# A change to a kernel

A Trainium2 kernel in raw Bass. Each change is traced through the code before it is run; then its result is given, and at the end why.

## The inputs

From the reference program:

~~~python
D_MODEL = 1024
BATCH = 1
SEQ = 256
DEPTH = 1
DEC_BATCH = 8
DEC_SEQ = 1
PAST_LEN = 1024
PAGE_SIZE = 128
SSM_EXPAND = 2
D_INNER = SSM_EXPAND * D_MODEL
SSM_HEAD_DIM = 64
SSM_HEADS = D_INNER // SSM_HEAD_DIM
SSM_GROUPS = 4
SSM_HEADS_PER_GROUP = SSM_HEADS // SSM_GROUPS
D_STATE = 128
CONV_WIDTH = 4
CONV_DIM = D_INNER + 2 * SSM_GROUPS * D_STATE
SSD_CHUNK = 128
ATTN_HEAD_DIM = 64
HEADS_PER_DIL_GROUP = 4
DIL_GROUPS = ((128, 1), (512, 4), (2048, 16))
N_ATTN_HEADS = HEADS_PER_DIL_GROUP * len(DIL_GROUPS)
ATTN_WIDTH = N_ATTN_HEADS * ATTN_HEAD_DIM
ATTN_OUT_WIDTH = HEADS_PER_DIL_GROUP * ATTN_HEAD_DIM
PROJ_SIZES = (D_INNER, CONV_DIM, SSM_HEADS, ATTN_WIDTH, ATTN_WIDTH, ATTN_WIDTH, D_MODEL, D_MODEL)
D_IN_PROJ = D_INNER + CONV_DIM + SSM_HEADS + 3 * ATTN_WIDTH + 2 * D_MODEL
N_EXPERTS = 32
TOP_K = 4
D_FF = D_MODEL
SWIGLU_LIMIT = 7.0
SWIGLU_ALPHA = 1.702
MOE_BLOCK = 128
ALPHA = (2.0 * DEPTH) ** 0.25
BETA = (8.0 * DEPTH) ** -0.25
~~~

The reference program's inputs, by name, type and shape:

~~~text
x_prompt: float32 [1, 256, 1024]
x_sample: float32 [8, 1, 1024]
state_ssm: float32 [1, 8, 32, 64, 128]
state_conv: float32 [1, 8, 3, 3072]
cache_kv_w128: float32 [1, 8, 128, 2, 4, 64]
cache_kv_w512: float32 [1, 8, 512, 2, 4, 64]
cache_kv_w2048: float32 [1, 8, 2048, 2, 4, 64]
w_in: float32 [1, 1024, 9504]
conv_w: float32 [1, 4, 3072]
conv_b: float32 [1, 3072]
dt_bias: float32 [1, 32]
a_log: float32 [1, 32]
d_skip: float32 [1, 32]
ssm_norm_g: float32 [1, 2048]
w_out_ssm: float32 [1, 2048, 1024]
w_out_attn: float32 [1, 256, 1024]
w_out: float32 [1, 1024, 1024]
ln1_g: float32 [1, 1024]
ln1_b: float32 [1, 1024]
w_router: float32 [1, 1024, 32]
b_router: float32 [1, 32]
w_gate_up: float32 [1, 32, 1024, 2048]
b_gate_up: float32 [1, 32, 2048]
w_down: float32 [1, 32, 1024, 1024]
b_down: float32 [1, 32, 1024]
ln2_g: float32 [1, 1024]
ln2_b: float32 [1, 1024]
~~~

## The kernel

This version passes the check below. Parts that the changes do not touch are left out, as marked.

~~~python
from contextlib import ExitStack
import numpy as np
import concourse.bass as bass
from concourse import mybir
F32 = mybir.dt.float32
F32R = mybir.dt.float32r
I32 = mybir.dt.int32
U32 = mybir.dt.uint32
ALU = mybir.AluOpType
ACT = mybir.ActivationFunctionType
X = mybir.AxisListType.X
P = 128
D = 1024
KT = D // P
TP, TS = 256, 8
T = TP + TS
INNER, HEADS, HP, NST, GROUPS = 2048, 32, 64, 128, 4
# ... lines 18 to 20 left out
ZT, XT, QT, GT = 16, 24, 18, 16
# ... lines 22 to 34 left out
NE, TOPK, FF = 32, 4, 1024
LIMIT, SW_ALPHA = 7.0, 1.702
BLK = 64
# ... lines 38 to 43 left out
N_SSM, N_ATT, N_OUT = 8, 1, 4
HSN = 2
GU_CH, DN_CH = 4, 2
SLOTS = 6
PAIR = GU_CH + DN_CH
NQ, QW = 4, 32
def bc(ap, shape):
    return ap.broadcast_to(shape)
def build(nc, x_prompt, x_sample, state_ssm, state_conv, cache_kv_w128, cache_kv_w512, cache_kv_w2048, w_in,
# ... lines 53 to 61 left out
    def S(name):
        if name not in sems:
            sems[name] = keep.enter_context(nc.semaphore(name))
        return sems[name]
# ... lines 66 to 68 left out
        def then(self, ins):
            self.n = self.n + 1
            ins.then_inc(self.sem, 1)
            self.eng.wait_ge(self.sem, self.n)
    with keep:
        def sb(stack, name, shape, dt=F32):
            return stack.enter_context(nc.sbuf_tensor(name, shape, dt))
        psum = keep.enter_context(nc.psum_tensor("psum", [P, 8, 512], F32))
        bank = [psum[:, i, :] for i in range(8)]
# ... lines 78 to 87 left out
        def stage(name):
            return S(next(s for s, names in STAGES.items() if name in names))
        def reached(name):
            s, names = next((s, names) for s, names in STAGES.items() if name in names)
            return S(s), names.index(name) + 1
        ident = sb(keep, "ident", [P, P])
        ones = sb(keep, "ones", [P, P])
        later = sb(keep, "later", [P, P])
        iota64 = sb(keep, "iota64", [P, BLK])
# ... lines 97 to 117 left out
        SM, XB = 0, 912
        QK = XB + XT * T
        ZA = QK + QT * T
        SA = ZA + ZT * T
# ... lines 122 to 132 left out
        qkv = place(QK, "qkv", [P, QT, T])
        zz = place(ZA, "zz", [P, ZT, T])
        gates = place(SA, "gates", [P, GT, T])
        xh = place(XX, "xh", [P, KT, T], F32R)
        xl = place(XX + KT * T, "xl", [P, KT, T], F32R)
        stsum = place(QK + 3936, "stsum", [P, XT, TS])
        stprod = place(QK + 4128, "stprod", [P, XT, TS, CW - 1])
        x_tok = place(ZA, "x_tok", [P, 3, D])
        wdt = place(QK + 1024, "wdt", [P, KT, HEADS])
        wdt_h = place(QK + 1280, "wdt_h", [P, KT, HEADS], F32R)
        wdt_l = place(QK + 1536, "wdt_l", [P, KT, HEADS], F32R)
        tail = place(QK, "tail", [11, XT, P])
        cs = place(QK + 12 * T, "cs", [P, XT, 32])
# ... lines 146 to 167 left out
        rstd = place(HA + 6208, "rstd", [P, GROUPS, T])
# ... lines 169 to 179 left out
        qk = place(QK, "qk", [P, 2, 3, 256])
        pj = place(QK + 1536, "pj", [P, TS, 3, QW])
        sown = place(QK + 2304, "sown", [P, 2, 256])
        own_head = place(QK + 2816, "own_head", [P, NQ])
        own_token = place(QK + 2824, "own_token", [P, NQ])
# ... lines 185 to 195 left out
        wmh = place(HA, "wmh", [P, 4, CH])
        wmx = place(XX, "wmx", [P, 2, CH])
        moe = ExitStack()
# ... lines 199 to 209 stand in the diff
        gate = sb(moe, "gate", [P, 3, TOPK])
        gsum = sb(moe, "gsum", [P, 3])
        pick = sb(moe, "pick", [P, 3, TOPK, NE])
        pick2 = sb(moe, "pick2", [P, 3, TOPK, NE])
        mask = sb(moe, "mask", [P, 3, NE])
        gm = sb(moe, "gm", [P, 3, NE])
        gmT = sb(moe, "gmT", [NE, T])
        strict = sb(moe, "strict", [P, P])
# ... lines 218 to 220 left out
        spare64 = sb(moe, "spare64", [P, NE])
        first64 = sb(moe, "first64", [P, NE])
        fold = sb(moe, "fold", [P, NE])
        lpart = sb(moe, "lpart", [P, T])
# ... lines 225 to 230 stand in the diff
        tab = sb(moe, "tab", [1, MAX_BLK + 5], I32)
        lnst = sb(moe, "lnst", [P, 3, 16])
        oneh = sb(moe, "oneh", [P, 3, BLK])
        ohg = sb(moe, "ohg", [P, 3, 2, BLK])
# ... lines 235 to 238 left out
        gsam = sb(moe, "gsam", [P, BLK])
# ... lines 240 to 245 left out
        ysamp = sb(moe, "ysamp", [TS, D])
        yjunk = sb(moe, "yjunk", [TS, D])
        sums = sb(moe, "sums", [TS, 8])
        x1T = [xres[:, t, 0:KT * r].rearrange("p (k i) -> p k i", k=KT) for t, r in ((0, P), (1, P), (2, TS))]
        part_cols = (slice(0, P), slice(P + TS, T), slice(P, P + TS))
# ... lines 251 to 282 left out
        def moe_slot(m):
            at = m % SLOTS
            two = (whm[:, 0:2, :], wmh[:, 0:2, :], wmh[:, 2:4, :], wmx[:, :, :], wnat[:, 0:2, :], wnat[:, 2:4, :])[at]
# ... lines 286 to 294 left out
        def _(sp):
# ... lines 296 to 363 left out
            def native(i):
                if i < RING:
                    sp.wait_ge(S("tile_done"), 2 * (N_PROJ - RING + i) + 2)
                else:
                    sp.wait_ge(S("native_used"), i - RING + 1)
                dst = wnat[:, native_slot(i), :]
                if i < N_SSM:
                    pair, half = divmod(i, 2)
# ... lines 372 to 409 left out
            for m in range(10):
                if m == 4:
# ... lines 412 to 414 left out
                    sp.wait_ge(S("native_used"), N_SSM + 1)
                elif m == 5:
                    sp.wait_ge(S("native_used"), N_SSM + 3)
# ... lines 418 to 421 left out
                elif m < 8:
# ... lines 423 to 451 left out
            for t in range(2):
                for half in range(2):
                    cols = slice(512 * half, 512 * half + 512)
                    sp.wait_ge(S("y_ready"), 2 * t + half + 1)
                    sp.dma_start(y_prompt[0, t * P:(t + 1) * P, cols], x1[:, t, cols]).then_inc(S("y_out"), 16)
            sp.wait_ge(S("y_out"), 64)
        @block.gpsimd
        def _(pool):
            own = Chain(pool, "pool_chain")
            g = nc.gpsimd
            g.memset(ones[:, :], 1.0).then_inc(stage("ones_ready"), 1)
            g.memset(step64[:, :], float(BLK)).then_inc(S("pool_z"), 1)
# ... lines 464 to 468 left out
            with nc.allow_non_contiguous_dma(reason="32 words"):
# ... lines 470 to 473 left out
            g.affine_select(out=later[:, :], in_=later[:, :], compare_op=ALU.is_ge, fill=0.0, base=0,
                            pattern=[[1, P]], channel_multiplier=-1).then_inc(S("consts_ready"), 1)
            g.iota(iota64[:, :], [[1, BLK]], base=1, channel_multiplier=0,
                   allow_small_or_imprecise_dtypes=True).then_inc(S("consts_ready"), 1)
            def c_tile(gi):
                pool.wait_ge(S("cexp_done"), gi + 1)
                ct = xbc[:, C0 + gi, P:2 * P].unsqueeze(1)
                g.tensor_tensor(ctile[:, :, :], ctile[:, :, :], bc(ct, [P, HPG, P]), ALU.mult).then_inc(
                    S("ctile_ready"), 1)
            for gi in range(GROUPS):
                c_tile(gi)
            for gi in range(GROUPS):
# ... lines 486 to 489 left out
            pool.wait_ge(S("yz_ready"), GROUPS + 1)
            for blk, base in enumerate((0, P, 0)):
                g.iota(reli[:, blk * P:(blk + 1) * P], [[-1, P]], base=base,
                       channel_multiplier=1).then_inc(S("rel_ready"), 1)
            pool.wait_ge(S("pssm_out"), 16 * GROUPS)
            g.iota(sback[:, :], [[-1, P]], base=P, channel_multiplier=0,
                   allow_small_or_imprecise_dtypes=True).then_inc(S("rel_ready"), 1)
# ... lines 497 to 502 stand in the diff
                    h = gi * HG + hg
                    g.tensor_scalar(pa[:, h, P:3 * P], pa[:, h, P:3 * P], ast[:, 7, 1, h:h + 1], None,
                                    ALU.mult).then_inc(S("pa_ready"), 1)
            for gi, (w, _) in enumerate(DIL):
                if w > TP:
                    dst = prompt_kv[gi][0, 0, 0:w - TP].rearrange("(p a) t h e -> p a (t h e)", p=P)
                    g.dma_start(dst, bc(zero[:, :].unsqueeze(1), [P, (w - TP) // P, 512])).then_inc(
                        S("zeros_out"), 16)
            pool.wait_ge(S("native_used"), N_SSM)
            g.memset(blkbase[:, :], 0.0).then_inc(S("pool_z"), 1)
            g.tensor_tensor(strict[:, :], later[:, :], ident[:, :], ALU.subtract).then_inc(S("ecol_ready"), 1)
            for dst, pattern, base in ((ecol[:, :], [[1, NE]], 0), (spare64[:, :], [[-BLK, NE]], BLK * (NE - 1)),
                                       (first64[:, :], [[BLK, NE]], 1),
                                       (limits[:, :, :].rearrange("p m e -> p (m e)"), [[BLK, TOPK], [0, NE]], BLK)):
                g.iota(dst, pattern, base=base, channel_multiplier=0,
                       allow_small_or_imprecise_dtypes=True).then_inc(S("ecol_ready"), 1)
            for n in range(MAX_OV):
                last = g.memset(ovc[0:1, n, :], float(n))
            last.then_inc(S("ecol_ready"), 1)
            g.iota(tabf[0:1, 0:MAX_BLK + 5], [[1, MAX_BLK + 5]], base=0, channel_multiplier=0,
                   allow_small_or_imprecise_dtypes=True).then_inc(S("ecol_ready"), 1)
# ... lines 524 to 526 left out
            def row_in_block(n, e):
                g.tensor_tensor(sl[:, :], slot[:, :, bass.ds(e, 1)].rearrange("p t e -> p (t e)"),
                                bc(blkbase[:, 0:1], [P, 3]), ALU.subtract).then_inc(S("sl_ready"), 1)
# ... lines 530 to 537 left out
            pool.wait_ge(*reached("slot_ready"))
# ... lines 539 to 544 left out
            with pool.Fori(1, nblk) as b:
# ... lines 546 to 550 left out
                pool.wait_ge(S("oneh_ready"), b + 1)
                row_in_block(b + 1, e2)
            rows_ = x1[0:TS, 2, :]
# ... lines 554 to 557 left out
            own.then(g.tensor_tensor(rows_, rows_, lnp[0:TS, 0, :], ALU.mult))
            g.tensor_tensor(rows_, rows_, lnp[0:TS, 1, :], ALU.add).then_inc(stage("ysamp_done"), 1)
# ... lines 560 to 562 left out
        def _(act):
# ... lines 564 to 601 left out
            def slot(m):
# ... lines 603 to 617 left out
                else:
                    a.activation(gates[:, m - G_AT, :], out, ACT.Sigmoid).then_inc(S("bank_free"), 1)
# ... lines 620 to 625 left out
            def tails_out(half):
                act.wait_ge(S("tail_psum"), 6 * half + 6)
# ... lines 628 to 635 left out
            for u in range(XT // 2):
                slot(2 * u)
                slot(2 * u + 1)
                if u == 0:
# ... lines 640 to 643 left out
                    a.activation(hcol[:, 2:3], hcol[:, 1:2], ACT.Exp).then_inc(S("dt_ln"), 1)
                if u == 1:
                    act.wait_ge(*reached("acum_ready"))
                    a.activation(dts[:, 4, 0:TP], dts[:, 4, 0:TP], ACT.Exp, scale=-1.0).then_inc(S("dt_exp"), 1)
                    a.activation(hcol[:, 4:5], acum[:, 1, P - 1:P], ACT.Exp).then_inc(S("dt_exp"), 1)
                    a.activation(dts[:, 7, 8:16], dts[:, 3, TP:T], ACT.Exp).then_inc(S("dt_exp"), 1)
# ... lines 650 to 671 left out
            def ssd_prepare(it):
# ... lines 673 to 679 left out
                if c == 1:
                    if gi:
                        act.wait_ge(S("ssd_y"), it - 1)
                    a.activation(ctile[:, :, :], lm, ACT.Exp).then_inc(S("cexp_done"), 1)
# ... lines 684 to 688 left out
                a.activation(lm, lm, ACT.Exp, scale=-1.0).then_inc(S("lexp_done"), 1)
# ... lines 690 to 719 left out
            act.wait_ge(S("ssd_y"), 2 * GROUPS)
            act.wait_ge(S("ssd_state"), 2 * GROUPS)
# ... lines 722 to 741 left out
            for gi in range(GROUPS):
                act.wait_ge(S("var_ready"), gi + 1)
                a.activation(rstd[:, gi, :], rstd[:, gi, :], ACT.Sqrt).then_inc(S("std_done"), 1)
            slot(68)
            slot(69)
            act.wait_ge(S("yz_ready"), GROUPS + 1)
# ... lines 748 to 751 left out
            slot(70)
            slot(71)
            act.wait_ge(*reached("qkvs_psum"))
            act.wait_ge(S("pssm_out"), 16 * GROUPS)
# ... lines 756 to 759 left out
            slot(72)
            slot(73)
# ... lines 762 to 781 left out
            for h in range(NH):
                act.wait_ge(S("amax_ready"), h + 1)
                a.activation(pa[:, h, 0:P], pa[:, h, 0:P], ACT.Exp, bias=ast[:, 1, 0, h:h + 1],
                             accum_out=ast[:, 2, 0, h:h + 1])
                a.activation(pa[:, h, P:3 * P], pa[:, h, P:3 * P], ACT.Exp, bias=ast[:, 1, 1, h:h + 1],
# ... lines 787 to 790 left out
            a.activation(ast[:, 5, :, :], ast[:, 5, :, :], ACT.Exp).then_inc(stage("aw_done"), 1)
# ... lines 792 to 810 left out
            a.activation(ss[:, :, :], ss[:, :, :], ACT.Exp).then_inc(stage("sexp_done"), 1)
# ... lines 812 to 814 left out
            a.activation(sst[:, 5, :], sst[:, 5, :], ACT.Exp).then_inc(stage("sw_done"), 1)
            act.wait_ge(*reached("pj_psum"))
            act.wait_ge(*reached("pj_clear"))
            for gi, (_, d) in enumerate(DIL):
# ... lines 819 to 821 left out
                             ACT.Copy).then_inc(S("pj_ready"), 1)
            act.wait_ge(S("oT_ready"), 3)
            act.wait_ge(S("kv_out"), 16 * 12)
            act.dma_start(xres[:, 0:2, :], x_prompt[0].rearrange("(t p) d -> p t d", p=P)).then_inc(S("xres_in"), 16)
# ... lines 826 to 833 stand in the diff
                act.wait_ge(S("var_ready"), GROUPS + nth + 1)
                a.activation(lnst[0:r, t, 14:15], lnst[0:r, t, 14:15], ACT.Sqrt).then_inc(S("std_done"), 1)
            deviation(2, 0)
            deviation(0, 1)
            act.wait_ge(S("x1T_psum"), 1)
            a.activation(x1T[2][:, :, :], bank[5][:, 0:KT * TS].rearrange("p (k i) -> p k i", k=KT), ACT.Copy).then_inc(
                S("x1T_ready"), 1)
            act.wait_ge(S("x1T_psum"), 2)
            a.activation(x1T[0][:, :, :], psum[:, 6:8, :].rearrange("p b (k i) -> p (b k) i", i=P), ACT.Copy).then_inc(
                S("x1T_ready"), 1)
            act.wait_ge(*reached("lpart0_psum"))
            a.activation(lpart[:, 0:P + TS], bank[4][:, 0:P + TS], ACT.Copy).then_inc(S("lpart_ready"), 1)
            deviation(1, 2)
            for half in range(2):
                act.wait_ge(S("x1T_psum"), 3 + half)
                a.activation(x1T[1][:, 4 * half:4 * half + 4, :], bank[half].rearrange("p (k i) -> p k i", i=P),
                             ACT.Copy).then_inc(S("x1T_ready"), 1)
            act.wait_ge(*reached("lpart1_psum"))
            a.activation(lpart[:, P + TS:T], bank[2][:, 0:P], ACT.Copy).then_inc(S("lpart_ready"), 1)
            act.dma_start(lnp[:, 0, :], ln2_g.broadcast_to([P, D])).then_inc(S("ln2_in"), 16)
            act.dma_start(lnp[:, 1, :], ln2_b.broadcast_to([P, D])).then_inc(S("ln2_in"), 16)
            act.wait_ge(*reached("gdiff_ready"))
            a.activation(gate[:, :, :], gate[:, :, :], ACT.Exp).then_inc(stage("gexp_done"), 1)
            act.wait_ge(*reached("gmT_psum"))
            a.activation(gmT[:, :], bank[3][0:NE, 0:T], ACT.Copy).then_inc(stage("gmT_ready"), 1)
            act.wait_ge(*reached("table_ready"))
            nblk = act.value_load(tab[0:1, MAX_BLK + 3:MAX_BLK + 4], min_val=NE, max_val=MAX_BLK)
            def sigmoid(b):
                act.wait_ge(S("gate_in"), b + 1)
# ... lines 863 to 867 left out
            def gate_rows(b):
                act.wait_ge(S("gt_done"), b + 1)
                a.activation(gtok[:, :], bank[2][:, 0:TP], ACT.Copy)
                a.activation(gsam[0:BLK, 0:TS], bank[2][0:BLK, TP:T], ACT.Copy)
                a.activation(gsam[BLK:P, QW:QW + TS], bank[2][BLK:P, TP:T], ACT.Copy).then_inc(S("gt_ready"), 1)
# ... lines 873 to 880 left out
            rows_, s = x1[0:TS, 2, :], sums
            a.activation(yjunk[:, :], rows_, ACT.Copy, scale=ALPHA).then_inc(S("ysamp_ready"), 1)
            act.wait_ge(S("sums_done"), 1)
            for half in range(2):
                a.activation(ysamp[:, 512 * half:512 * half + 512], bank[7][QW * half:QW * half + TS, :],
# ... lines 886 to 889 left out
            own.then(a.activation(s[:, 1:2], s[:, 0:1], ACT.Copy, scale=-1.0 / D))
            own.then(a.activation(yjunk[:, :], rows_, ACT.Square, bias=s[:, 1:2], accum_out=s[:, 3:4]))
            own.then(a.activation(s[:, 3:4], s[:, 3:4], ACT.Copy, scale=1.0 / D, bias=EPS))
# ... lines 893 to 901 left out
        def _(dve):
            v = nc.vector
            own = Chain(dve, "dve_chain")
            for k in range(KT):
                dve.wait_ge(S("xh_done"), k + 1)
                v.tensor_tensor(xl[:, k, :], bank[(k + 4) % 8][:, 0:T], xh[:, k, :].bitcast(F32), ALU.subtract).then_inc(
                    S("xl_done"), 1)
            def low(m):
# ... lines 910 to 912 left out
                v.tensor_tensor(half_of(wlow, m), half_of(wraw, m), high_of(m).bitcast(F32), ALU.subtract).then_inc(
# ... lines 914 to 917 left out
            v.tensor_tensor(wdt_l[:, :, :], wdt[:, :, :], wdt_h[:, :, :].bitcast(F32), ALU.subtract).then_inc(
# ... lines 919 to 930 left out
            own.then(v.tensor_tensor(stprod[:, :, :, :], cs[:, :, 5:29].rearrange("p f (b j) -> p f b j", j=CW - 1),
                                     bc(cs[:, :, 0:CW - 1].unsqueeze(2), [P, XT, TS, CW - 1]), ALU.mult))
# ... lines 933 to 947 left out
            v.tensor_copy(head4[:, :, :], bc(ident[0:HEADS, 0:HEADS].unsqueeze(2), [HEADS, HEADS, 4])).then_inc(
# ... lines 949 to 976 left out
            xs_ = xbc[:, X0:X0 + ZT, TP:T]
# ... lines 978 to 993 left out
            def ssd_scores(it):
# ... lines 995 to 997 left out
                v.tensor_tensor(lm, lm, bc(cbm[:, it % 2, :].unsqueeze(1), [P, HPG, P]), ALU.mult).then_inc(
                    S("scores_ready"), 1)
            def ssd_finish(it):
                gi, c = divmod(it, 2)
                cols = slice(c * P, (c + 1) * P)
# ... lines 1003 to 1059 left out
            dve.wait_ge(S("y_done"), 2 * GROUPS)
            dve.wait_ge(S("bank_free"), Q_AT)
            for i in range(ZT // 2):
                if i == 4:
                    dve.wait_ge(S("ysc_in"), 16)
                    v.tensor_tensor(xs_, ysf[:, :, :], xskip[:, :, :], ALU.add).then_inc(stage("ys_done"), 1)
                    dve.wait_ge(*reached("ys_done"))
                    v.tensor_tensor(zz[:, :, TP:T], zz[:, :, TP:T], xs_, ALU.mult).then_inc(S("yz_ready"), 1)
# ... lines 1068 to 1079 left out
            for gi in range(GROUPS):
                dve.wait_ge(S("std_done"), gi + 1)
# ... lines 1082 to 1135 left out
            def gated_a(pair):
                dve.wait_ge(S("native_used"), 2 * pair + 2)
# ... lines 1138 to 1145 left out
            def query_times_keys(b):
# ... lines 1147 to 1149 left out
                at = 2 * (b % 2)
# ... lines 1151 to 1153 left out
                v.tensor_tensor(pr[:, 0:2, :], keys01[:, :, b, :], bank[at].rearrange("p (g c) -> p g c", g=2), ALU.mult)
                v.tensor_tensor(pr[0:keys[2], 2, :], keys2[0:keys[2], b, :], bank[at + 1][0:keys[2], 0:256],
# ... lines 1156 to 1170 left out
            for gi, (w, d) in enumerate(DIL):
# ... lines 1172 to 1183 left out
            for gi in range(3):
                n = keys[gi]
                part = ss[:, gi * HG:(gi + 1) * HG, 0:n]
                at = bank[4][QW:QW + TS, 0:256] if gi == 2 else bank[4 + gi][0:TS, :]
                last = v.scalar_tensor_tensor(out=part, in0=at.rearrange("b (h j) -> b h j", j=n), scalar=SCALE, in1=part,
# ... lines 1189 to 1191 left out
            v.tensor_tensor(ss[:, :, :], ss[:, :, :], bc(sst[:, 0, :].unsqueeze(2), [TS, NH, P + 1]),
                            ALU.subtract).then_inc(stage("sarg_ready"), 1)
# ... lines 1194 to 1200 left out
            own.then(v.tensor_tensor(ss[:, :, :], ss[:, :, :], bc(sst[:, 7, :].unsqueeze(2), [TS, NH, P + 1]), ALU.mult))
            v.tensor_copy(sst[:, 1, :], sst[:, 7, :]).then_inc(stage("sp_ready"), 1)
            own.then(v.tensor_tensor(selfo[:, :].rearrange("b (h e) -> b h e", e=DH),
                                     vs.rearrange("b (h e) -> b h e", e=DH),
                                     bc(ss[:, :, P:P + 1], [TS, NH, DH]), ALU.mult))
# ... lines 1206 to 1212 left out
            v.tensor_tensor(sown[:, :, :].rearrange("p r (h e) -> p r h e", e=DH),
                            bank[5].rearrange("p (r h e) -> p r h e", r=2, e=DH),
                            bc(own_head[:, :].unsqueeze(1).unsqueeze(3), [P, 2, HG, DH]), ALU.mult).then_inc(
                S("sown_ready"), 1)
            dve.wait_ge(*reached("so_psum"))
            v.tensor_copy(oT[:, :, TP:T], bank[4][:, 0:2 * TS].rearrange("p (f b) -> p f b", b=TS)).then_inc(
                S("oT_ready"), 1)
# ... lines 1220 to 1225 stand in the diff
                ga = gates[:, 2 * pair:2 * pair + 2, :]
                v.tensor_tensor(ga, ga, gb, ALU.add).then_inc(S("merge_done"), 1)
            def statistics(t, nth):
                r = P if t < 2 else TS
                st = lnst[0:r, t, :]
                own.then(v.bn_aggr(st[:, 12:14], st[:, 0:12]))
                v.tensor_scalar(st[:, 14:15], st[:, 13:14], EPS, None, ALU.add).then_inc(S("var_ready"), 1)
            def scaled_rows(t, nth, done):
                r = P if t < 2 else TS
                st = lnst[0:r, t, :]
                for half in range(2):
                    cols = slice(512 * half, 512 * half + 512)
                    xs_ = x1[0:r, t, cols]
                    v.scalar_tensor_tensor(out=xs_, in0=xs_, scalar=st[:, 12:13], in1=lnp[0:r, 0, cols],
                                           op0=ALU.subtract, op1=ALU.mult)
                dve.wait_ge(S("std_done"), GROUPS + nth + 1)
                own.then(v.reciprocal(st[:, 14:15], st[:, 14:15]))
                for half in range(2):
                    cols = slice(512 * half, 512 * half + 512)
                    xs_ = x1[0:r, t, cols]
                    v.scalar_tensor_tensor(out=xs_, in0=xs_, scalar=st[:, 14:15], in1=lnp[0:r, 1, cols],
                                           op0=ALU.mult, op1=ALU.add).then_inc(S(done), 1)
            for z in (x1[:, 2, :], lg[:], ixf[:], gate[:], pick[:], mask[:]):
                last = v.memset(z, 0.0)
            own.then(last)
            v.memset(mx[:], 0.0)
            v.memset(cnt[:, 3, :], 1.0)
# ... lines 1253 to 1260 stand in the diff
                        cols = slice(256 * q, 256 * q + 256)
                        last = v.scalar_tensor_tensor(out=x1[0:r, t, cols], in0=xres[0:r, t, cols], scalar=ALPHA,
                                                      in1=bank[4][QW * q:QW * q + TS, 0:256], op0=ALU.mult, op1=ALU.add)
                    own.then(last)
                for half in range(2):
                    cols = slice(512 * half, 512 * half + 512)
# ... lines 1267 to 1282 stand in the diff
                own.then(v.tensor_tensor(pick[0:r, t, :, :], bc(ecol[0:r, :].unsqueeze(1), [r, TOPK, NE]),
                                         bc(ixf[0:r, t, 0:TOPK].unsqueeze(2), [r, TOPK, NE]), ALU.is_equal))
# ... lines 1285 to 1301 stand in the diff
            own.then(v.tensor_tensor(delta, incl, over_, ALU.subtract))
            own.then(v.scalar_tensor_tensor(out=delta, in0=delta, scalar=float(BLK), in1=spare64[:, :], op0=ALU.mult,
                                            op1=ALU.add))
            own.then(v.scalar_tensor_tensor(out=slot[:, :, :], in0=rank, scalar=float(BLK), in1=each_tile(delta),
                                            op0=ALU.is_ge, op1=ALU.mult))
# ... lines 1307 to 1316 stand in the diff
            own.then(v.tensor_tensor(gate[:, :, :], gate[:, :, :], bc(gsum[:, :].unsqueeze(2), [P, 3, TOPK]), ALU.mult))
            own.then(v.tensor_tensor(pick2[:, :, :, :].rearrange("p t j e -> p (t j) e"),
                                     pick[:, :, :, :].rearrange("p t j e -> p (t j) e"),
                                     bc(gate[:, :, :].rearrange("p t j -> p (t j)").unsqueeze(2), [P, 3 * TOPK, NE]),
# ... lines 1321 to 1326 left out
            own.then(v.tensor_tensor(ovc[:, :, :], ovc[:, :, :], bc(incl[0:1, :].unsqueeze(1), [1, MAX_OV, NE]),
# ... lines 1328 to 1337 left out
            def one_hot(n):
                dve.wait_ge(S("sl_ready"), n + 1)
                dve.wait_ge(S("ohg_ready"), n)
                v.tensor_tensor(oneh[:, :, :], bc(iota64[:, :].unsqueeze(1), [P, 3, BLK]),
                                bc(sl[:, :].unsqueeze(2), [P, 3, BLK]), ALU.is_equal).then_inc(S("oneh_ready"), 1)
            def gated(b):
                dve.wait_ge(S("oneh_ready"), b + 1)
                dve.wait_ge(S("gcol_ready"), b + 1)
                v.tensor_tensor(ohg[:, :, :, :], bc(oneh[:, :, :].unsqueeze(2), [P, 3, 2, BLK]),
                                bc(gcol[:, :].unsqueeze(2).unsqueeze(3), [P, 3, 2, BLK]), ALU.mult).then_inc(
                    S("ohg_ready"), 1)
            def hidden(b):
# ... lines 1350 to 1354 left out
                v.tensor_tensor(hb[:, :].rearrange("p (h f r) -> p h f r", h=2, r=QW),
                                hturn[:, :].rearrange("p (h f r) -> p h f r", h=2, r=QW),
                                bc(bcur[:, :].unsqueeze(1).unsqueeze(3), [P, 2, 2 * KT, QW]), ALU.add).then_inc(
# ... lines 1358 to 1386 left out
            for t in range(2):
                dve.wait_ge(S("sums_done"), 2 + t)
                for half in range(2):
                    cols = slice(512 * half, 512 * half + 512)
                    own.then(v.scalar_tensor_tensor(out=x1[:, t, cols], in0=x1[:, t, cols], scalar=ALPHA,
                                                    in1=bank[3 + 2 * t + half], op0=ALU.mult, op1=ALU.add))
                    last = v.bn_stats(lnst[:, t, 6 * half:6 * half + 6], x1[:, t, cols])
                own.then(last)
                if t == 1:
                    dve.wait_ge(*reached("ystd_ready"))
                    v.reciprocal(sums[:, 5:6], sums[:, 4:5]).then_inc(stage("yrstd_ready"), 1)
# ... lines 1398 to 1400 left out
        def _(pe):
# ... lines 1402 to 1443 left out
            def conv_tails(u):
# ... lines 1445 to 1449 left out
                for f in (2 * u, 2 * u + 1):
                    at = bank[3 + f // 4] if f < 12 else bank[f // 4 - 3]
# ... lines 1452 to 1477 left out
            mm(bank[2][:, 0:HEADS], ones[0:HEADS, :], dts[:, 6, 0:HEADS], start=True, stop=True).then_inc(stage("dt_psum"), 1)
# ... lines 1479 to 1482 left out
            def ssd_prepare(it):
                gi, c = divmod(it, 2)
                cols = slice(c * P, (c + 1) * P)
# ... lines 1486 to 1488 left out
                else:
                    pe.wait_ge(S("consts_ready"), 2)
# ... lines 1491 to 1495 left out
                mm(bank[1][:, P:2 * P], xbc[:, B0 + gi, cols], xbc[:, C0 + gi, cols], start=True, stop=True).then_inc(
# ... lines 1497 to 1527 left out
            def bc_spread(b):
# ... lines 1529 to 1532 left out
                for gi in range(GROUPS):
                    rows_ = slice(QW * gi, QW * gi + QW)
                    one = QW * gi + QW - TS + b
# ... lines 1536 to 1556 left out
            def square_sums(gi):
                pe.wait_ge(S("ysq_sum"), gi + 1)
                mm(bank[gi][:, 0:T], ones[:, :], ysq[:, gi % 2, 0, :], start=True, stop=True).then_inc(S("ss_psum"), 1)
# ... lines 1560 to 1567 left out
            pe.wait_ge(S("var_ready"), GROUPS)
            pe.wait_ge(S("hout_ready"), GROUPS)
# ... lines 1570 to 1589 left out
            def from_ssm(n):
                pair, r = divmod(n, 4)
# ... lines 1592 to 1595 left out
                if r == 0 and pair:
                    pe.wait_ge(S("a_read"), pair)
# ... lines 1598 to 1604 left out
                if r % 2:
                    last.then_inc(S("native_used"), 1)
# ... lines 1607 to 1618 left out
            def weights_times_v(m):
                hg, gi = divmod(m, 3)
                pe.wait_ge(S("pT_ready"), m + 1)
                rows_ = slice(DH * (hg % 2), DH * (hg % 2) + DH)
                cols = slice((hg // 2) * P, (hg // 2) * P + P)
                vcol = slice((hg % 2) * DH, (hg % 2) * DH + DH)
                vt = kvtok[:, :, 6 + 2 * gi + hg // 2, vcol]
                mm(bank[2][rows_, cols], vt[:, 0, :], pT[:, m % 2, 0:P], start=(gi == 0), stop=(gi == 2))
                mm(bank[3][rows_, cols], vt[:, 0, :], pT[:, m % 2, P:2 * P], start=(gi == 0), stop=False)
                mm(bank[3][rows_, cols], vt[:, 1, :], pT[:, m % 2, 2 * P:3 * P], start=False,
                   stop=(gi == 2)).then_inc(S("pv_done"), 1)
            def query_spread(b):
                if b >= 2:
                    pe.wait_ge(S("qk_made"), b - 1)
                one = bc(ident[0:TS, b:b + 1], [TS, P])
                q = qkvs[:, 0:6, :].rearrange("b f c -> b (f c)")
                at = 2 * (b % 2)
                mm(bank[at], one, q[:, 0:512], start=True, stop=True)
                mm(bank[at + 1][:, 0:256], one, q[:, 512:768], start=True, stop=True).then_inc(S("q_psum"), 1)
# ... lines 1638 to 1652 left out
            for n in range(NH + 1):
                if n == 4:
                    pe.wait_ge(S("qk_done"), TS)
                    pe.wait_ge(S("score_read"), NH)
                    for h in range(NH):
                        gi, hg = divmod(h, HG)
                        k = keys[gi]
                        at = bank[4][QW:QW + TS, hg * k:hg * k + k] if gi == 2 else bank[4 + gi][0:TS, hg * k:hg * k + k]
                        last = (mm if gi == 2 else tr)(at, stok[0:k, h, :], ident[0:k, 0:k])
# ... lines 1662 to 1691 left out
                    last = mm(bank[4][:, TS * f + NQ * r:TS * f + NQ * r + NQ], sown[:, r, f * P:(f + 1) * P],
                              own_token[:, :], start=False, stop=(r == 1))
            last.then_inc(stage("so_psum"), 1)
            def native_rows(i):
# ... lines 1696 to 1701 stand in the diff
                if m == 6:
                    pe.wait_ge(S("a_read"), 4)
                for a_ in range(2):
                    last = mm(bank[m][:, 0:T], w[:, a_, m * P:(m + 1) * P], oT[:, a_, :], start=(a_ == 0),
                              stop=(a_ == 1))
# ... lines 1707 to 1709 left out
            w = [native_rows(N_SSM + N_ATT + j) for j in range(N_OUT)]
            for k in range(KT):
                for q in range(NQ):
                    last = mm(bank[4][QW * q:QW * q + TS, 0:256], gates[:, k, TP:T], w[k // 2][:, k % 2, 256 * q:256 * q + 256],
                              start=(k == 0), stop=(k == KT - 1))
            last.then_inc(S("mix_psum"), 1)
            def turn_rows(t, ks):
                r = P if t < 2 else TS
                for k in ks:
                    at = (bank[6 + k // 4][:, (k % 4) * P:(k % 4 + 1) * P], bank[k // 4][:, (k % 4) * P:(k % 4 + 1) * P],
# ... lines 1720 to 1740 stand in the diff
                for q in range(NQ):
                    last = mm(at[QW * q:QW * q + QW, cols], wr[:, 4 * i + q, :], x1T[t][:, 4 * i + q, :], start=(i == 0),
                              stop=(i == 1))
                return last
            def logits_sum(t):
                at = (bank[5][:, P:P + NE], bank[3][:, 0:NE], bank[5][0:TS, P + NE:P + 2 * NE])[t]
# ... lines 1747 to 1761 stand in the diff
            for i in range(2):
                pe.wait_ge(S("x1T_ready"), 3 + i)
                last = logits_part(1, i)
# ... lines 1765 to 1784 stand in the diff
                        mm(bank[3 + 2 * t + half], gmT[:, t * P:(t + 1) * P], bdn[:, 512 * half:512 * half + 512],
                           start=True, stop=False)
                mm(bank[7][0:BLK, :], zero[:, 0:BLK], zero[:, :], start=True, stop=False)
                for half in range(2):
                    mm(bank[7][QW * half:QW * half + TS, :], gmT[:, TP:T], bdn[:, 512 * half:512 * half + 512],
                       start=False, stop=False)
            def gather(n):
                pe.wait_ge(S("oneh_ready"), n + 1)
                for h in range(2):
                    for t in range(3):
                        for q in range(NQ):
                            src = x1[:, t, :].rearrange("p (j q i a) -> p q j a i", q=NQ, i=QW, a=2)[:, q, :, :, :]
                            last = mm(bank[0][q * QW:(q + 1) * QW, 256 * h:256 * h + 256], oneh[:, t, h * QW:(h + 1) * QW],
                                      src, start=(t == 0), stop=(t == 2))
                last.then_inc(S("gath_done"), 1)
            def gate_up(b, m0, rep):
                pe.wait_ge(S("xst_ready"), b + 1)
                for j in range(GU_CH):
                    moe_landed(pe, m0 + j, rep)
                    w = moe_slot(m0 + j).rearrange("p (a u j q c) -> p a q u j c", a=2, u=2, j=2, q=NQ)
                    for a_ in range(2):
                        k = 2 * j + a_
                        for h in range(2):
                            for q in range(NQ):
                                last = mm(bank[h][q * QW:(q + 1) * QW, :], xst[:, h, k, :], w[:, a_, q, :, :, :],
                                          start=(k == 0), stop=(k == KT - 1))
                    last.then_inc(S("chunk_used"), 1)
            def down(b, m0, rep, final=False):
                pe.wait_ge(S("hst_ready"), b + 1)
                pe.wait_ge(S("gt_ready"), b + 1)
                for j in range(DN_CH):
# ... lines 1816 to 1819 left out
                    for c in range(4):
# ... lines 1821 to 1823 left out
                        for half in range(2):
                            col = c * D + 512 * half
                            last = mm(bank[2][BLK * half:BLK * half + BLK, :], hst[:, k, :, :].rearrange("p h r -> p (h r)"),
# ... lines 1827 to 1833 left out
            def combine(b, final):
                pe.wait_ge(S("orow_ready"), b + 1)
                if final:
                    mm(bank[7][0:BLK, :], gsam[:, :], orow[:, :], start=False, stop=True).then_inc(S("sums_done"), 1)
                for t in range(2):
                    for half in range(2):
                        rows_ = slice(BLK * half, BLK * half + BLK)
                        last = mm(bank[3 + 2 * t + half], gtok[rows_, t * P:(t + 1) * P], orow[rows_, :], start=False,
                                  stop=final)
                    if final:
# ... lines 1844 to 1849 stand in the diff
                r = P if t < 2 else TS
                last = tr(bank[3][0:NE, t * P:t * P + r], gm[0:r, t, :], ident[0:r, 0:r])
            last.then_inc(stage("gmT_psum"), 1)
            gate_up(0, 0, 0)
# ... lines 1854 to 1868 left out
_INS = ["x_prompt", "x_sample", "state_ssm", "state_conv", "cache_kv_w128", "cache_kv_w512", "cache_kv_w2048", "w_in",
        "conv_w", "conv_b", "dt_bias", "a_log", "d_skip", "ssm_norm_g", "w_out_ssm", "w_out_attn", "w_out", "ln1_g",
        "ln1_b", "w_router", "b_router", "w_gate_up", "b_gate_up", "w_down", "b_down", "ln2_g", "ln2_b"]
_KV = [w for w, _ in DIL]
_OUTS = ([(1, TP, D), (TS, 1, D), (1, 1, HEADS, HP, NST), (1, 1, CW - 1, CONV_DIM)]
# ... lines 1874 to 1876 left out
def kernel(**inputs):
# ... lines 1878 to 1885 left out
    for i, shape in enumerate(_OUTS):
# ... lines 1887 to 1890 left out
~~~

## The check

Each version is built for the chip and then run in the instruction-level simulator with its race detector on. The run must end, and the outputs must be finite and agree with the reference within bounds. A version can fail by a data race, a semaphore race, a deadlock, NaN or inf, wrong values, a read of memory that it has not written, or a refusal by the build. The simulator fills memory that was never written with NaN and refuses most reads of bytes that still belong to an earlier tile.

## Change 1, to the kernel above

~~~diff
--- before.py
+++ after.py
@@ -199,11 +199,13 @@
         xres = sb(moe, "xres", [P, 3, D])
         lnp = sb(moe, "lnp", [P, 2, D])
         bdn = sb(moe, "bdn", [NE, D])
+        sb(moe, "moe_gap", [P, QK - 6144])
+        x1 = sb(moe, "x1", [P, 3, D])
+        lg = sb(moe, "lg", [P, 3, NE])
         wr = sb(moe, "wr", [P, KT, NE])
         br = sb(moe, "br", [P, NE])
-        sb(moe, "moe_gap", [P, QK - 6432])
-        x1 = sb(moe, "x1", [P, 3, D])
-        lg = sb(moe, "lg", [P, 3, NE])
+        lncol = sb(moe, "lncol", [P, KT])
+        bw = sb(moe, "bw", [P, NE])
         mx = sb(moe, "mx", [P, 3, 8])
         ix = sb(moe, "ix", [P, 3, 8], U32)
         ixf = sb(moe, "ixf", [P, 3, 8])
@@ -225,6 +227,7 @@
         cnt = sb(moe, "cnt", [P, 4, NE])
         slot = sb(moe, "slot", [P, 3, NE])
         sl = sb(moe, "sl", [P, 3])
+        sl0 = sb(moe, "sl0", [P, 3])
         blkbase = sb(moe, "blkbase", [P, 1])
         ovc = sb(moe, "ovc", [1, MAX_OV, NE])
         tabf = sb(moe, "tabf", [1, MAX_BLK + 5])
@@ -497,6 +500,10 @@
             pool.wait_ge(S("scores_psum"), NH)
             pool.wait_ge(S("qkvs_ready"), 2)
             g.memset(pj[:, :, :, :], 0.0).then_inc(stage("pj_clear"), 1)
+            with nc.allow_non_contiguous_dma(reason="one column per partition"):
+                g.dma_start(wr[:, :, :], w_router[0].rearrange("(k p) e -> p k e", p=P)).then_inc(S("router_w"), 16)
+                g.dma_start(br[:, :], b_router.broadcast_to([P, NE])).then_inc(S("router_w"), 16)
+                g.dma_start(lncol[:, :], ln1_b[0].rearrange("(k p) -> p k", p=P)).then_inc(S("router_w"), 16)
             pool.wait_ge(*reached("coef_ready"))
             for hg in range(HG):
                 for gi in range(3):
@@ -826,8 +833,6 @@
             act.dma_start(xres[0:TS, 2, :], x_sample.rearrange("b s d -> (b s) d")).then_inc(S("xres_in"), 16)
             act.dma_start(lnp[:, 0, :], ln1_g.broadcast_to([P, D])).then_inc(S("xres_in"), 16)
             act.dma_start(lnp[:, 1, :], ln1_b.broadcast_to([P, D])).then_inc(S("xres_in"), 16)
-            act.dma_start(wr[:, :, :], w_router[0].rearrange("(k p) e -> p k e", p=P)).then_inc(S("router_in"), 16)
-            act.dma_start(br[:, :], b_router.broadcast_to([P, NE])).then_inc(S("router_in"), 16)
             act.dma_start(bdn[:, :], b_down[0]).then_inc(S("router_in"), 16)
             def deviation(t, nth):
                 r = P if t < 2 else TS
@@ -1220,6 +1225,9 @@
             gated_a(3)
             for pair in range(KT // 2):
                 dve.wait_ge(S("branch_b"), pair + 1)
+                if pair == 0:
+                    dve.wait_ge(S("router_w"), 48)
+                    v.tensor_tensor(bw[:, :], bank[0][:, 288:288 + NE], br[:, :], ALU.add).then_inc(S("bw_ready"), 1)
                 gb = gates[:, KT + 2 * pair:KT + 2 * pair + 2, :]
                 own.then(v.tensor_tensor(gb, psum[:, 2 * pair:2 * pair + 2, 0:T], gb, ALU.mult))
                 dve.wait_ge(S("a_read"), pair + 1)
@@ -1253,8 +1261,11 @@
             own.then(v.memset(gsum[:], 1.0))
             own.then(v.tensor_reduce(fold[:, :], ident[:, :].rearrange("p (q e) -> p e q", e=NE), X, ALU.add))
             dve.wait_ge(S("xres_in"), 64)
-            for nth, t in enumerate((2, 0, 1)):
+            dve.wait_ge(S("ecol_ready"), 7)
+            dve.wait_ge(S("bw_ready"), 1)
+            def centred(nth, t):
                 r = P if t < 2 else TS
+                st = lnst[0:r, t, :]
                 dve.wait_ge(S("mix_psum"), nth + 1)
                 if t == 2:
                     for q in range(NQ):
@@ -1267,16 +1278,32 @@
                     if t < 2:
                         own.then(v.scalar_tensor_tensor(out=x1[0:r, t, cols], in0=xres[0:r, t, cols], scalar=ALPHA,
                                                         in1=bank[2 * t + half], op0=ALU.mult, op1=ALU.add))
-                    last = v.bn_stats(lnst[0:r, t, 6 * half:6 * half + 6], x1[0:r, t, cols])
+                    last = v.bn_stats(st[:, 6 * half:6 * half + 6], x1[0:r, t, cols])
                 own.then(last)
                 statistics(t, nth)
-                scaled_rows(t, nth, "x1_rows")
-            dve.wait_ge(S("router_in"), 48)
-            dve.wait_ge(S("ecol_ready"), 7)
+                for half in range(2):
+                    cols = slice(512 * half, 512 * half + 512)
+                    xs_ = x1[0:r, t, cols]
+                    v.scalar_tensor_tensor(out=xs_, in0=xs_, scalar=st[:, 12:13], in1=lnp[0:r, 0, cols],
+                                           op0=ALU.subtract, op1=ALU.mult).then_inc(S("x1_rows"), 1)
+            def one_over(nth, t):
+                r = P if t < 2 else TS
+                st = lnst[0:r, t, :]
+                dve.wait_ge(S("std_done"), GROUPS + nth + 1)
+                own.then(v.reciprocal(st[:, 14:15], st[:, 14:15]))
+            def normed(t, turned):
+                r = P if t < 2 else TS
+                dve.wait_ge(S("x1T_psum"), turned)
+                for half in range(2):
+                    cols = slice(512 * half, 512 * half + 512)
+                    xs_ = x1[0:r, t, cols]
+                    v.scalar_tensor_tensor(out=xs_, in0=xs_, scalar=lnst[0:r, t, 14:15], in1=lnp[0:r, 1, cols],
+                                           op0=ALU.mult, op1=ALU.add).then_inc(S("x1_done"), 1)
             logits = (bank[5][:, P:P + NE], bank[3][:, 0:NE], bank[5][0:TS, P + NE:P + 2 * NE])
             def choose(t):
                 r = P if t < 2 else TS
-                own.then(v.tensor_tensor(lg[0:r, t, :], logits[t], br[0:r, :], ALU.add))
+                own.then(v.scalar_tensor_tensor(out=lg[0:r, t, :], in0=logits[t], scalar=lnst[0:r, t, 14:15],
+                                                in1=bw[0:r, :], op0=ALU.mult, op1=ALU.add))
                 own.then(v.max(mx[0:r, t, :], lg[0:r, t, :]))
                 own.then(v.max_index(ix[0:r, t, :], mx[0:r, t, :], lg[0:r, t, :]))
                 own.then(v.tensor_copy(ixf[0:r, t, :], ix[0:r, t, :]))
@@ -1285,17 +1312,32 @@
                 v.tensor_reduce(mask[0:r, t, :], pick[0:r, t, :, :].rearrange("p j e -> p e j"), X,
                                 ALU.add).then_inc(S("mask_made"), 1)
                 v.tensor_scalar(gate[0:r, t, :], mx[0:r, t, 0:TOPK], mx[0:r, t, 0:1], None, ALU.subtract)
+            centred(0, 2)
+            centred(1, 0)
+            one_over(0, 2)
+            one_over(1, 0)
+            normed(2, 1)
+            normed(0, 2)
             dve.wait_ge(*reached("logits0_psum"))
             choose(0)
             choose(2)
+            centred(2, 1)
+            one_over(2, 1)
             dve.wait_ge(*reached("logits1_psum"))
             choose(1)
             v.tensor_copy(gsum[:, 0:1], gsum[:, 0:1]).then_inc(stage("gdiff_ready"), 1)
+            normed(1, 4)
             dve.wait_ge(*reached("rank_psum"))
-            rank, total = bank[6][:, 0:3 * NE].rearrange("p (t e) -> p t e", e=NE), bank[6][:, 3 * NE:4 * NE]
+            rank, total = bank[6][:, 0:3 * NE].rearrange("p (t e) -> p t e", e=NE), bank[7][:, 0:NE]
             over_, incl, delta, ones_ = cnt[:, 0, :], cnt[:, 1, :], cnt[:, 2, :], cnt[:, 3, :]
             def each_tile(ap):
                 return bc(ap.unsqueeze(1), [P, 3, NE])
+            dve.wait_ge(S("consts_ready"), 2)
+            dve.wait_ge(S("mask_made"), 3)
+            own.then(v.scalar_tensor_tensor(out=sl0[:, :].unsqueeze(2), in0=rank[:, :, 0:1], scalar=1.0,
+                                            in1=mask[:, :, 0:1], op0=ALU.add, op1=ALU.mult))
+            v.tensor_tensor(oneh[:, :, :], bc(iota64[:, :].unsqueeze(1), [P, 3, BLK]), bc(sl0[:, :].unsqueeze(2), [P, 3, BLK]),
+                            ALU.is_equal).then_inc(S("oneh_ready"), 1)
             own.then(v.tensor_tensor(above[:, :, :], bc(total.unsqueeze(1), [P, TOPK, NE]), limits[:, :, :], ALU.is_gt))
             own.then(v.tensor_reduce(over_, above[:, :, :].rearrange("p m e -> p e m"), X, ALU.add))
             own.then(v.tensor_tensor_scan(incl, ones_, over_, 0.0, ALU.mult, ALU.add))
@@ -1307,10 +1349,6 @@
             own.then(v.tensor_tensor(slot[:, :, :], slot[:, :, :], rank, ALU.add))
             own.then(v.tensor_tensor(slot[:, :, :], slot[:, :, :], each_tile(first64[:, :]), ALU.add))
             v.tensor_tensor(slot[:, :, :], slot[:, :, :], mask[:, :, :], ALU.mult).then_inc(stage("slot_ready"), 1)
-            dve.wait_ge(*reached("slot_ready"))
-            dve.wait_ge(S("consts_ready"), 2)
-            v.tensor_tensor(oneh[:, :, :], bc(iota64[:, :].unsqueeze(1), [P, 3, BLK]), bc(slot[:, :, 0:1], [P, 3, BLK]),
-                            ALU.is_equal).then_inc(S("oneh_ready"), 1)
             dve.wait_ge(*reached("gexp_done"))
             own.then(v.tensor_reduce(gsum[:, :], gate[:, :, :], X, ALU.add))
             own.then(v.reciprocal(gsum[:, :], gsum[:, :]))
@@ -1696,6 +1734,9 @@
                 native_ready(pe, i)
                 return wnat[:, native_slot(i), :].rearrange("p (a n) -> p a n", a=2)
             from_ssm(15)
+            pe.wait_ge(S("router_w"), 48)
+            for k in range(KT):
+                mm(bank[0][:, 288:288 + NE], bc(lncol[:, k:k + 1], [P, P]), wr[:, k, :], start=(k == 0), stop=(k == KT - 1))
             pe.wait_ge(S("oT_ready"), 3)
             w = native_rows(N_SSM)
             for m in range(KT):
@@ -1720,21 +1761,6 @@
                           bank[5][:, TS * k:TS * k + TS])[t]
                     last = tr(at, x1[0:r, t, k * P:(k + 1) * P], ident[0:r, 0:r])
                 last.then_inc(S("x1T_psum"), 1)
-            for t in range(2):
-                for j in range(N_OUT):
-                    for a_ in range(2):
-                        for half in range(2):
-                            last = mm(bank[2 * t + half], gates[:, 2 * j + a_, t * P:t * P + P],
-                                      w[j][:, a_, 512 * half:512 * half + 512], start=(j == 0 and a_ == 0),
-                                      stop=(j == N_OUT - 1 and a_ == 1))
-                    if j == N_OUT - 1:
-                        last.then_inc(S("mix_psum"), 1)
-                    elif t == 1:
-                        last.then_inc(S("native_used"), 1)
-                    if t == 1 and j == 2:
-                        pe.wait_ge(S("x1_rows"), 4)
-                        turn_rows(2, range(KT))
-                        turn_rows(0, range(KT))
             def logits_part(t, i):
                 at = bank[2] if t == 1 else bank[4]
                 cols = slice(0, P) if t == 1 else part_cols[t]
@@ -1747,15 +1773,40 @@
                 return mm(at, lpart[:, part_cols[t]], fold[:, :], start=True, stop=True)
             def rank_of(at, m, s, first, final):
                 return mm(bank[6][:, at * NE:(at + 1) * NE], m[:, :], mask[:, s, :], start=first, stop=final)
-            pe.wait_ge(S("router_in"), 48)
-            pe.wait_ge(S("x1T_ready"), 2)
-            for t in (0, 2):
-                logits_part(t, 0)
-                last = logits_part(t, 1)
-            last.then_inc(stage("lpart0_psum"), 1)
-            pe.wait_ge(S("lpart_ready"), 1)
-            logits_sum(0)
-            logits_sum(2).then_inc(stage("logits0_psum"), 1)
+            for t in range(2):
+                for j in range(N_OUT):
+                    for a_ in range(2):
+                        if t == 1 and j == 3 and a_ == 1:
+                            pe.wait_ge(S("lpart_ready"), 1)
+                            logits_sum(0)
+                            logits_sum(2).then_inc(stage("logits0_psum"), 1)
+                        for half in range(2):
+                            last = mm(bank[2 * t + half], gates[:, 2 * j + a_, t * P:t * P + P],
+                                      w[j][:, a_, 512 * half:512 * half + 512], start=(j == 0 and a_ == 0),
+                                      stop=(j == N_OUT - 1 and a_ == 1))
+                    if j == N_OUT - 1:
+                        last.then_inc(S("mix_psum"), 1)
+                    elif t == 1:
+                        last.then_inc(S("native_used"), 1)
+                    if t == 1 and j == 1:
+                        pe.wait_ge(S("x1_rows"), 4)
+                        turn_rows(2, range(KT))
+                        turn_rows(0, range(KT))
+                    if t == 1 and j == 2:
+                        pe.wait_ge(S("x1T_ready"), 2)
+                        for at in (0, 2):
+                            logits_part(at, 0)
+                            last = logits_part(at, 1)
+                        last.then_inc(stage("lpart0_psum"), 1)
+            pe.wait_ge(S("ecol_ready"), 7)
+            pe.wait_ge(S("mask_made"), 2)
+            rank_of(0, strict, 0, True, True)
+            rank_of(2, ones, 0, True, False)
+            rank_of(2, strict, 2, False, True)
+            for s in (0, 2):
+                rank_of(1, ones, s, s == 0, False)
+            for s in (0, 2):
+                mm(bank[7][:, 0:NE], ones[:, :], mask[:, s, :], start=(s == 0), stop=False)
             for i in range(2):
                 pe.wait_ge(S("x1_rows"), 5 + i)
                 turn_rows(1, range(4 * i, 4 * i + 4))
@@ -1765,20 +1816,12 @@
             last.then_inc(stage("lpart1_psum"), 1)
             pe.wait_ge(S("lpart_ready"), 2)
             logits_sum(1).then_inc(stage("logits1_psum"), 1)
-            pe.wait_ge(S("ecol_ready"), 7)
-            pe.wait_ge(S("mask_made"), 2)
-            rank_of(0, strict, 0, True, True)
-            rank_of(2, ones, 0, True, False)
-            rank_of(2, strict, 2, False, True)
-            for s in (0, 2):
-                rank_of(1, ones, s, s == 0, False)
             pe.wait_ge(S("mask_made"), 3)
             rank_of(1, strict, 1, False, True)
-            for s in range(3):
-                last = rank_of(3, ones, s, s == 0, s == 2)
-            last.then_inc(stage("rank_psum"), 1)
+            mm(bank[7][:, 0:NE], ones[:, :], mask[:, 1, :], start=False, stop=True).then_inc(stage("rank_psum"), 1)
             def experts_bias():
                 pe.wait_ge(*reached("gmT_ready"))
+                pe.wait_ge(S("router_in"), 16)
                 pe.wait_ge(*reached("zero_ready"))
                 for t in range(2):
                     for half in range(2):
@@ -1844,6 +1887,7 @@
                         last.then_inc(S("sums_done"), 1)
                 if not final:
                     mm(bank[7][0:BLK, :], gsam[:, :], orow[:, :], start=False, stop=False)
+            pe.wait_ge(S("x1_done"), 6)
             gather(0)
             pe.wait_ge(*reached("gm_ready"))
             for t in range(3):
~~~

### Trace

1. The diff, hunk by hunk.
 - Allocation: `wr`, `br` move behind `lg`; new `lncol`, `bw`; `moe_gap` becomes QK-6144; new `sl0`.
 - Pool: three DMAs (`wr`, `br`, `lncol`) on `router_w` after `pj_clear`.
 - ACT: the `wr`, `br` loads go; `bdn` stays on `router_in`.
 - DVE: `bw` from bank 0 columns 288:320; `centred`/`one_over`/`normed` replace `scaled_rows`; `choose` applies rstd; `total` moves to bank 7; `sl0` and the first `oneh` come early.
 - PE: `bw` matmuls in bank 0; transposes, partial logits and sums interleave with the t=1 mix; ranks 0, 2 move early; total in bank 7; `router_in` 16; `x1_done` 6 before `gather(0)`.

2. Allocation. `xres` 3072 + `lnp` 2048 + `bdn` 1024 = 6144 words; the old gap also took off 256 + 32 = 288, giving 6432. `x1` therefore starts at the same word. `wr` now lies 3072 + 96 = 3168 words past it. If the stack starts at word zero, that is QK+3168, beyond `own_token` (QK+2824, 4 words) and inside the old `qkv` range of 18*264 = 4752 words. Which reads of `qkv` tiles 12 and up are still open after `scores_psum` NH and `qkvs_ready` 2 stands in lines left out. Later `moe` tensors shift by 328 words, then by more after `sl0`; the total cannot be formed. This place stays open.

3. Loads. Three increments of 16 make 48, and both PE and DVE wait for `S("router_w"), 48`, the full sum. `bdn` alone leaves 16 on `router_in`; `experts_bias` waits for 16. Counts agree.

4. The `bw` product. lhsT is `lncol[:, k:k+1]` spread over P columns, rhs `wr[:, k, :]`. The output in every row is the sum of ln1_b*wr, both split as "(k p)". Could its bank 0 group spoil the branch matmul on columns 0:264? That one follows on PE with start at a_=0; clearing bits leaves data, and columns 288:320 are not written again by it. DVE reads after `branch_b` 1, which a later PE matmul raises. Whether bank 0's earlier readers are finished before the matmul rests partly on hidden lines; `weights_times_v` waits for `pT_ready` up to 12.

5. Algebra. `centred` leaves (x-mean)*g in `x1`; the transposes take that; `choose` forms logits*rstd + `bw`. That equals the logits of the normalized row plus `br`. One PSUM input, one SBUF input: legal.

6. Semaphore run. mix_psum: sample 1, t=0 2, t=1 3; `centred` waits for 1, 2, 3. `x1_rows`: 2, 4, then 5 and 6. PE at t=1, j=1 waits for 4, supplied by the first two `centred` calls with mix_psum 2. At j=2 it waits for `x1T_ready` 2; ACT gets there once `var_ready` has GROUPS+2. At j=3, a_=1 it waits for `lpart_ready` 1, which ACT raises after `lpart0_psum`. DVE then passes `logits0_psum` and reaches `centred(2, 1)` at mix_psum 3. No cycle appears.

7. Banks. The t=1 mix accumulates in 2 and 3; interleaved work uses 5, 6, 7 for turns, 4 for parts, 5 for sums. None starts in 2 or 3. Bank 4's sample mix was read before `x1_rows` reached 4. Ranks enter bank 6 after ACT's copy of 6:8 (`x1T_ready` 2). The open group 1 in bank 6 sees no other start before `rank_of(1, strict, 1, False, True)`; the total has bank 7 alone, three masks, last carrying `rank_psum`.

8. First one-hot. For expert 0, `first64` is 1, so a rank below 64 gives slot rank+1; (rank+1)*mask gives the same. Rank 64 or more gives at least 65, outside 1..64. Equal to the old row. `mask_made` 3 and `own.then` order the operands.

9. Rows of `x1`. `normed(2, 1)`, `normed(0, 2)`, `normed(1, 4)` wait until the transposes have read their tile: x1T_psum 1, 2 and 4. `x1_done` reaches 6, and `gather(0)` waits for 6. The write after read on `x1` is closed.

10. The other operand of `normed` is `lnp[0:r, 1, cols]`, ln1_b. Who rewrites `lnp`, and after what? ACT: `act.wait_ge(*reached("lpart1_psum"))`, the `lpart` copy with `lpart_ready`, then immediately `act.dma_start(lnp[:, 0, :], ln2_g...)` and `act.dma_start(lnp[:, 1, :], ln2_b...)`. The printed lines are continuous there, with no wait on DVE between.
 Before the change, `scaled_rows(1, 2)` read both halves of `lnp` and raised `x1_rows` with the second pass; PE waited for it before turning tile 1, and `lpart1_psum` came later. That chain covered ln1_b.
 Now `x1_rows` 5 and 6 come from the first pass, which reads only `lnp[:, 0, :]`. So ln2_g is ordered and ln2_b is not.

11. Following tile 1: ACT copies `lpart` (2), issues both DMAs; PE runs `logits_sum(1)` and raises `logits1_psum`; DVE waits for that, runs the whole of `choose(1)`, raises `gdiff_ready`, and only then enters `normed(1, 4)`. Its waits name `x1T_psum` 4, nothing on `ln2_in`, and nothing from it reaches ACT before the DMA. ACT's next wait, `gdiff_ready`, is after the DMAs and also precedes `normed(1, 4)`. The DMA write to `lnp[:, 1, :]` and the DVE reads are unordered on every schedule. Per the Trainium skill (the architecture overview), engines run in parallel and synchronize only through semaphores.

12. Timing. The Trainium skill's DMA page puts a fixed cost near 2 µs on a DMA; `choose(1)` alone is seven chained DVE operations, so ln2_b may land before or during the read. Tile 1 could then also get ln2_b for ln1_b, giving wrong values, but the race detector would report the conflict first.

13. `normed(2, 1)` and `normed(0, 2)` precede `centred(2, 1)` in DVE order, whose `x1_rows` leads to `lpart1_psum`; those reads are covered.

14. Weighing: the `lnp[:, 1, :]` conflict is certain from printed lines. The placement of `wr` is only possible, and would most likely be a race too. No deadlock or refusal was found. The forecast is a data race between ACT's load of ln2_b and the DVE read in `normed(1, 4)`.

Verdict before the run: it fails with a data race (chance of passing: 4 in 100).

### Result

The version failed with a data race.

~~~text
RaceCondition: Single-core race (core 0)
READ(lnp) without proper synchronization with prior op WRITE(lnp) that updates ln2_in to 32, but this READ only waited on ln2_in >= 0. The prior op is SDMA packets on HWDGE queue of Activation (qActDynamicHW) engines 0,1,2,3,4,5,6,7,8,9,10,11,12,13,14,15 (#26 on engine 0).
Prior Instruction I-1503 : ACT DMACopy out=[dt.float32@lnp_set+1024:[[2048, 128], [1, 1024]]] in=[dt.float32@in_ln2_b_dram_set:[[0, 128], [1, 1024]]] queue=qActDynamicHW mode=Copy oob_is_err=True cce_op=AluOpType.bypass single_packet=False ant_dge_precooked=True  update:S[ln2_in]+=16
Current Instruction I-2570 : DVE TensorScalarPtr wait:S[x1T_psum]>=4 out=[dt.float32@x1_set+1024:[[3072, 128], [1, 512]]] in=[dt.float32@x1_set+1024:[[3072, 128], [1, 512]], dt.float32@lnst_set+30:[[48, 128], [1, 1]], dt.float32@lnp_set+1024:[[2048, 128], [1, 512]]] op0=AluOpType.mult reverse0=False op1=AluOpType.add reverse1=False apply_transpose=False is_tensor_scalar_addr=False is_scalar_tensor_tensor=True is_tensor_tensor_scan=False negate_second_output=False  update:S[x1_done]++1
~~~

## Trying a fix

Steps 10 and 11 found it: WRITE I-1503 is ACT's ln2_b load (`ln2_in` to 32), READ I-2570 is `normed(1, 4)` on `lnp` offset 1024. The load must wait for `x1_done` 6. `ln2_g` is already ordered and stays.

~~~diff
--- before.py
+++ after.py
@@ -857,7 +857,8 @@
             a.activation(lpart[:, P + TS:T], bank[2][:, 0:P], ACT.Copy).then_inc(S("lpart_ready"), 1)
             act.dma_start(lnp[:, 0, :], ln2_g.broadcast_to([P, D])).then_inc(S("ln2_in"), 16)
-            act.dma_start(lnp[:, 1, :], ln2_b.broadcast_to([P, D])).then_inc(S("ln2_in"), 16)
             act.wait_ge(*reached("gdiff_ready"))
             a.activation(gate[:, :, :], gate[:, :, :], ACT.Exp).then_inc(stage("gexp_done"), 1)
+            act.wait_ge(S("x1_done"), 6)
+            act.dma_start(lnp[:, 1, :], ln2_b.broadcast_to([P, D])).then_inc(S("ln2_in"), 16)
             act.wait_ge(*reached("gmT_psum"))
             a.activation(gmT[:, :], bank[3][0:NE, 0:T], ACT.Copy).then_inc(stage("gmT_ready"), 1)
~~~

All six passes that read `lnp[:, 1, :]` raise `x1_done`, so a wait for 6 covers them. No cycle arises: `normed(1, 4)` precedes DVE's waits for `rank_psum` and `gexp_done`, and needs only increments ACT has already allowed. `ln2_in` still totals 32. A reader waiting for less than 32 in left-out lines is unlikely. The remaining risk is a later fault hidden by this race, for example in the moved tensors or the early `oneh`. Chance of passing: 86 in 100.

The patched version passed the check.

The run confirms that this race is gone and that the new wait does not deadlock; the patched version was not run on a chip. The patch cures the fault and keeps the whole change. It moves the ln2_b load behind `choose(1)`, the gate Exp and `normed(1, 4)`; the ln2_g load stays early. The six passes named above are the reads of ln1_b in `lnp[:, 1, :]`; Pool's final add reads ln2_b there and raises `ysamp_done` instead. The word on readers waiting for less than 32 rests on left-out lines.

## Why change 1 failed

The architecture page of the Trainium skill decides it: engines run in parallel and synchronize only through semaphores, and unsynced access to one memory is a real hazard. Before the change, `scaled_rows` raised `x1_rows` only on its second pass, which read `lnp[0:r, 1, cols]`, so the same load was protected. A chip would be exposed to wrong rows too (not run).

The trace in hindsight. The forecast was right, and steps 10 and 11 decided it.

Step 12 is false in "`choose(1)` alone is seven chained DVE operations": it has seven operations, but five go through `own.then`; the mask `tensor_reduce` and the gate `tensor_scalar` do not. The finding does not need the count.

Steps 2 and 4 left the placement of `wr` and the earlier readers of bank 0 open, on left-out lines, and step 14 called a fault from the placement only possible, most likely a race if there was one. The patched version changes neither and passed, so the simulator raised no fault there; this does not settle the chip.

To carry over. When a computation is split so that an existing semaphore is raised by an earlier pass, list every buffer the later pass still reads or writes, and check that each access that must come after that pass is ordered after it, directly or through a chain of waits. The old count alone may no longer give that order.
